# A change to a kernel

A Trainium2 kernel in Tile for eight cores. Each change is traced through the code before it is run; then its result is given, and at the end why.

## The inputs

From the reference program:

~~~python
D_MODEL = 2048
BATCH = 1
SEQ = 256
DEPTH = 1
A_W = D_MODEL // 2
A_GROUPS = 8
A_GW = A_W // A_GROUPS
CHUNK = 128
B_W = D_MODEL // 2
HY_ORDER = 2
HY_EMB = 33
HY_FW = 64
HY_MIN_DECAY = -math.log(1e-2) / 1.5
HY_MAX_DECAY = -math.log(1e-2) / 0.3
C_N = 64
C_W = D_MODEL // 2
C_H = C_W // C_N
W_LORA = 48
A_LORA = 48
V_LORA = 32
G_LORA = 128
N_DIR = 2
N_BRANCH = 3
C_IN = 3 * C_W + G_LORA + N_DIR * W_LORA + N_DIR * A_LORA
N_IN = 2 * A_W + 3 * B_W + C_IN + N_BRANCH * D_MODEL
D_FF = -(-8 * D_MODEL // (3 * 256)) * 256
RMS_EPS = 1e-6
LN_EPS = 1e-5
GN_EPS = 64e-5
kernel_name = 'hybrid_gmlp_hyena_rwkv7_bidir_encoder'
_first_inputs = setup_float32
_narrow_inputs = setup_float32
~~~

The reference program's inputs, by name, type and shape, before any split over the cores:

~~~text
x: bfloat16 [1, 256, 2048]
norm_mix_g: bfloat16 [1, 2048]
w_in: bfloat16 [1, 2048, 14656]
gm_ln_g: bfloat16 [1, 1024]
gm_ln_b: bfloat16 [1, 1024]
gm_ws: bfloat16 [1, 8, 128, 128]
gm_bs: bfloat16 [1, 8, 128]
hy_conv_w: bfloat16 [1, 3, 3072]
hy_conv_b: bfloat16 [1, 3072]
hy_w1: bfloat16 [1, 33, 64]
hy_b1: bfloat16 [1, 64]
hy_w2: bfloat16 [1, 64, 64]
hy_b2: bfloat16 [1, 64]
hy_w3: bfloat16 [1, 64, 64]
hy_b3: bfloat16 [1, 64]
hy_w4: bfloat16 [1, 64, 4096]
hy_freq: bfloat16 [1, 64]
hy_log_decay: bfloat16 [1, 2, 2, 1024]
hy_bias_d: bfloat16 [1, 2, 1024]
rw_mu_prev: bfloat16 [1, 3392]
rw_mu_next: bfloat16 [1, 3392]
rw_w0: bfloat16 [1, 2, 1024]
rw_w2: bfloat16 [1, 2, 48, 1024]
rw_a0: bfloat16 [1, 2, 1024]
rw_a2: bfloat16 [1, 2, 48, 1024]
rw_v0: bfloat16 [0, 1024]
rw_v1: bfloat16 [0, 1024, 32]
rw_v2: bfloat16 [0, 32, 1024]
rw_g2: bfloat16 [1, 128, 1024]
rw_k_k: bfloat16 [1, 1024]
rw_k_a: bfloat16 [1, 1024]
rw_r_k: bfloat16 [1, 16, 64]
rw_ln_g: bfloat16 [1, 1024]
rw_ln_b: bfloat16 [1, 1024]
w_branch_a: bfloat16 [1, 1024, 2048]
w_branch_b: bfloat16 [1, 1024, 2048]
w_branch_c: bfloat16 [1, 1024, 2048]
w_out: bfloat16 [1, 2048, 2048]
norm_ffn_g: bfloat16 [1, 2048]
w_ffn_gate: bfloat16 [1, 2048, 5632]
w_ffn_up: bfloat16 [1, 2048, 5632]
w_ffn_down: bfloat16 [1, 5632, 2048]
norm_final_g: bfloat16 [2048]
~~~

## The kernel

This version passes the check below. Parts that the changes do not touch are left out, as marked.

~~~python
import math
import numpy as np
import ml_dtypes
from concourse import bass, mybir
from concourse.kernels.custom_comms.mesh import tile_mesh_allgather_device
BF = mybir.dt.bfloat16
F32 = mybir.dt.float32
U16 = mybir.dt.uint16
AF = mybir.ActivationFunctionType
ALU = mybir.AluOpType
AX = mybir.AxisListType
GROUPS = [list(range(8))]
AG = "R p f -> S p R f"
T = 256
D = 2048
KT = 16
OFF_AU, OFF_AV = 0, 1024
OFF_B = 2048
OFF_C = OFF_B + 3072
OFF_LORA = OFF_C + 3072
OFF_G = OFF_C + 3392
FFC = 704
TWO_PI = 2.0 * math.pi
MAGIC = 1.5 * 2.0 ** 23
def input_shard_spec():
    ax = ("core_a", "core_b", "hbm")
    return {
# ... lines 28 to 40 left out
    }
def _bf(a):
    return np.ascontiguousarray(np.asarray(a, np.float64).astype(ml_dtypes.bfloat16))
def _constants():
    t = np.linspace(0.0, 1.0, T, dtype=np.float32)[:, None]
    bands = 16
# ... lines 47 to 51 left out
    th = 2.0 * math.pi * (n + 0.5) / (2 * T)
# ... lines 53 to 65 left out
    ident = np.eye(128)
# ... lines 67 to 69 left out
    hm = hb[:, ::64]
    cb = np.concatenate([ident, hb, np.ones((128, 128)), hm], 1)
    c32 = np.zeros((128, 8), np.float32)
# ... lines 73 to 75 left out
    c32[0, 2] = 0.0
# ... lines 77 to 81 left out
        c32=c32, id32=np.eye(128, dtype=np.float32), on32=np.ones((128, 128), np.float32),
    )
def kernel(tc, ins, outs, dbg=None):
    nc = tc.nc
    C = {k: nc.inline_tensor(v, name="c_" + k) for k, v in _constants().items()}
    pid_sp = nc.sync.partition_id()
    pid_act = nc.scalar.partition_id()
    w_in = ins["w_in"][0]
    TT, STT, TS = nc.vector.tensor_tensor, nc.vector.scalar_tensor_tensor, nc.vector.tensor_scalar
    act = nc.scalar.activation
    mm = nc.tensor.matmul
    out = outs[0][0]
    with tc.sbuf_pool(name="keep", bufs=1) as kp, \
# ... lines 95 to 98 left out
        def P(pool, shape, dt=F32, tag=None):
            return pool.tile(shape, dt, tag=tag or pool_tag[id(pool)], name="ps")
        pool_tag = {id(pmm): "mm", id(ptr): "tr", id(pwk): "wk", id(phy): "hy"}
        def S(shape, dt, name, **kw):
            return kp.tile(shape, dt, name=name, **kw)
        wb = {nm: S([128, 8, 256], BF, "wb_" + nm) for nm in "bac"}
        wo = S([128, KT, 256], BF, "wo")
        wgu = [S([128, 2, 4, FFC], BF, f"wgu{q}") for q in range(2)]
        with tc.sbuf_pool(name="wproj", bufs=1) as wp, tc.sbuf_pool(name="mid", bufs=1) as mp:
            def M_(shape, dt, name, **kw):
                return mp.tile(shape, dt, name=name, **kw)
            ip_cm = tc.sbuf_pool(name="init", bufs=1)
            ip = ip_cm.__enter__()
            def E(shape, dt, name, **kw):
                return ip.tile(shape, dt, name=name, **kw)
# ... lines 114 to 122 left out
            for j, nm in enumerate(("hy_b1", "hy_b2", "hy_b3", "hy_freq")):
                nc.scalar.dma_start(out=pkm[j:j + 1, :], in_=ins[nm][:])
            c32 = S([128, 8], F32, "c32")
            nc.gpsimd.dma_start(out=c32[:], in_=C["c32"][:])
            id32 = S([128, 128], F32, "id32")
            on32 = S([128, 128], F32, "on32")
            w2p = M_([96, 2, 128], BF, "w2p")
            a2p = M_([96, 2, 128], BF, "a2p")
            pk = E([32, 128], BF, "pk")
            nc.vector.memset(pk[:], 0.0)
            nc.vector.memset(w2p[:], 0.0)
            nc.vector.memset(a2p[:], 0.0)
            nc.vector.memset(on32[:], 1.0)
            LM = M_([128, 2, 4, 4, 128], BF, "LM")
            Lt = M_([128, 2, 4, 128], BF, "Lt")
            nc.vector.memset(LM[:], 0.0)
            nc.vector.memset(Lt[:], 0.0)
            featsT = E([33, T], F32, "featsT")
# ... lines 141 to 145 left out
            nc.gpsimd.dma_start(out=w2b[:, 1], in_=ins["hy_w3"][0])
            pid_pool = nc.gpsimd.partition_id()
            R_MUP, R_MUN, R_W0, R_A0, R_KK, R_KA, R_RK, R_CW, R_CB, R_FG = 0, 6, 12, 14, 16, 17, 18, 19, 28, 31
            pkf = E([2, 128], BF, "pkf")
            for nm, r0 in (("rw_mu_prev", R_MUP), ("rw_mu_next", R_MUN)):
                mu = ins[nm][0]
                nc.gpsimd.dma_start(out=pk[r0 + 4:r0 + 6, 0:96], in_=mu[3200:3392].rearrange("(s c) -> s c", s=2))
                nc.gpsimd.dma_start(
                    out=pk[r0:r0 + 3, :],
                    in_=mu[0:3072].rearrange("(s c) -> s c", s=3)[:, bass.ds(pid_pool * 128, 128)])
                nc.gpsimd.dma_start(out=pk[r0 + 3:r0 + 4, :], in_=mu[3072:3200].rearrange("(s c) -> s c", s=1))
            nc.gpsimd.dma_start(out=pk[R_W0:R_W0 + 2, :], in_=ins["rw_w0"][0])
            nc.gpsimd.dma_start(out=pk[R_A0:R_A0 + 2, :], in_=ins["rw_a0"][0])
            nc.gpsimd.dma_start(out=pk[R_KK:R_KK + 1, :], in_=ins["rw_k_k"][:])
            nc.gpsimd.dma_start(out=pk[R_KA:R_KA + 1, :], in_=ins["rw_k_a"][:])
            nc.gpsimd.dma_start(out=pk[R_RK:R_RK + 1, :], in_=ins["rw_r_k"].rearrange("o h c -> o (h c)"))
# ... lines 162 to 169 left out
            w4 = M_([64, 4, 128], BF, "w4")
            nc.gpsimd.dma_start(
                out=w4[:], in_=ins["hy_w4"][0].rearrange("k (s c) -> k s c", s=4)[:, :, bass.ds(pid_pool * 128, 128)])
            ld_bc = M_([128, 4, 128], BF, "ld_bc")
            nc.gpsimd.dma_start(
                out=ld_bc[:], in_=ins["hy_log_decay"][0].rearrange("d o c -> (d o) c").partition_broadcast(128))
            sk_bc = M_([128, 2, 128], BF, "sk_bc")
            nc.gpsimd.dma_start(out=sk_bc[:], in_=ins["hy_bias_d"][0].partition_broadcast(128))
            fwd = M_([128, 2, 2, T], BF, "fwd")
            inv = M_([128, 2, 3, T], BF, "inv")
            def wseg(name, off, width=128):
                t = wp.tile([128, KT, width], BF, name=name, tag=f"w{width}", bufs=5 if width == 128 else 2)
                nc.sync.dma_start(
                    out=t[:], in_=w_in[:, bass.ds(pid_sp * width + off, width)].rearrange("(k p) c -> p k c", p=128))
                return t
            wl = wp.tile([128, KT, 320], BF, name="wl")
            nc.sync.dma_start(out=wl[:], in_=w_in[:, OFF_LORA:OFF_LORA + 320].rearrange("(k p) c -> p k c", p=128))
            w_k = wseg("w_k", OFF_C + 1024)
            for t_, nm in ((w2p, "rw_w2"), (a2p, "rw_a2")):
                for d in range(2):
# ... lines 190 to 206 left out
            bs = M_([1, 128], BF, "bs")
            nc.sync.dma_start(out=bs[:], in_=ins["gm_bs"][0])
            vec = M_([128, 4, 128], BF, "vec")
            for j, nm in enumerate(("gm_ln_g", "gm_ln_b", "rw_ln_g", "rw_ln_b")):
                nc.gpsimd.dma_start(out=vec[:, j], in_=ins[nm][0].partition_broadcast(128))
            w_g = [None] * 3
            for b in (0, 1):
                w_g[b] = wseg(f"w_g{b}", OFF_G + 2048 * b, 256)
            gf_bc = S([128, 256], BF, "gf_bc")
            nc.gpsimd.dma_start(out=gf_bc[:], in_=ins["norm_final_g"][:].partition_broadcast(128))
            for nm in ("a", "b", "c"):
                nc.sync.dma_start(out=wb[nm][:], in_=ins["w_branch_" + nm][0].rearrange("(k p) c -> p k c", p=128))
            w_g[2] = wseg("w_g2", OFF_G + 4096, 256)
            nc.sync.dma_start(out=wo[:], in_=ins["w_out"][0].rearrange("(k p) c -> p k c", p=128))
            def load_gu(q):
                for i, nm in enumerate(("w_ffn_gate", "w_ffn_up")):
                    nc.sync.dma_start(out=wgu[q][:, i],
                                      in_=ins[nm][0].rearrange("(k p) c -> p k c", p=128)[:, 4 * q:4 * q + 4])
            load_gu(0)
            load_gu(1)
# ... lines 227 to 230 left out
            for tt in range(2):
                act(junk[:], x[:, tt], AF.Square, accum_out=ms[:, tt:tt + 1])
                TS(ms[:, tt:tt + 1], ms[:, tt:tt + 1], 1.0 / D, 1e-6, ALU.mult, ALU.add)
                nc.gpsimd.tensor_tensor(out=rs[:, tt:tt + 1], in0=ms[:, tt:tt + 1], in1=nhalf, op=ALU.pow)
                TS(x[:, tt], x[:, tt], rs[:, tt:tt + 1], None, ALU.mult)
            pgm = P(ptr, [128, 20], BF)
            nc.tensor.transpose(pgm[:, 0:16], pkg[:], ident[0:16, 0:16])
            nc.tensor.transpose(pgm[0:64, 16:20], pkm[:], ident[0:4, 0:4])
            gx = S([128, 16], F32, "gx")
# ... lines 240 to 284 left out
            ip_cm.__exit__(None, None, None)
            ep_cm = tc.sbuf_pool(name="work", bufs=1, reuse_waits="tile")
            ep = ep_cm.__enter__()
            def E(shape, dt, name, **kw):
                return ep.tile(shape, dt, name=name, **kw)
            def proj(wt, j=None):
                ps = P(pmm, [128, T])
                lo, w = (0, 128) if j is None else (j if isinstance(j, tuple) else (j * 128, 128))
                for k in range(KT):
                    mm(ps[0:w], lhsT=wt[:, k, lo:lo + w], rhs=hT[:, k], start=(k == 0), stop=(k == KT - 1))
                return ps
            pads = []
            def mix(ps, s_c, b_c, s_p, s_n, o, M=128):
                pd = E([128, T + 2], F32, "pad", bufs=3)
                nc.gpsimd.memset(pd[:, 0:T + 2:T + 1], 0.0)
                act(pd[0:M, 1:T + 1], ps[0:M], AF.Copy)
                t_ = E([128, T], F32, "mt", bufs=3)
                if b_c is None:
                    act(t_[0:M], ps[0:M], AF.Copy, scale=s_c[0:M])
                else:
                    act(t_[0:M], ps[0:M], AF.Identity, scale=s_c[0:M], bias=b_c[0:M])
                STT(t_[0:M], pd[0:M, 0:T], s_p[0:M], t_[0:M], ALU.mult, ALU.add)
                STT(o, pd[0:M, 2:T + 2], s_n[0:M], t_[0:M], ALU.mult, ALU.add)
            def cmix(ps, i, o, M=128):
                mix(ps, om[:, i:i + 1], None, pp[:, R_MUP + i:R_MUP + i + 1], pp[:, R_MUN + i:R_MUN + i + 1], o, M)
            wdT = E([96, T], BF, "wdT")
            cmix(proj(wl, (128, 96)), 4, wdT[:], 96)
            act(wdT[:], wdT[:], AF.Tanh)
            kT = E([128, T], BF, "kT")
            cmix(proj(w_k), 1, kT[:])
            sw = E([128, 2, T], F32, "sw")
            pw_ = P(pwk, [128, 2, T])
            for d in range(2):
                mm(pw_[:, d], lhsT=w2p[:, d], rhs=wdT[:], start=True, stop=True)
            for d in range(2):
                act(sw[:, d], pw_[:, d], AF.Tanh, scale=0.5, bias=hb0[:, d:d + 1])
            TS(sw[:], sw[:], 0.5, 0.5, ALU.mult, ALU.add)
            adT = E([96, T], BF, "adT")
            cmix(proj(wl, (224, 96)), 5, adT[:], 96)
            aT = E([128, 2, T], BF, "aT")
            pa_ = P(pwk, [128, 2, T])
            for d in range(2):
                mm(pa_[:, d], lhsT=a2p[:, d], rhs=adT[:], start=True, stop=True)
            for d in range(2):
                act(aT[:, d], pa_[:, d], AF.Tanh, scale=0.5, bias=hb0[:, 2 + d:3 + d])
            rT = E([128, T], BF, "rT")
            cmix(proj(w_r), 0, rT[:])
            vT = E([128, T], BF, "vT")
            cmix(proj(w_v), 2, vT[:])
# ... lines 334 to 353 left out
            bT = E([128, 2, T], BF, "bT")
# ... lines 355 to 369 left out
            DEC = math.exp(-0.5)
# ... lines 371 to 379 left out
            AR = E([128, 2, 2, 2, 128], BF, "AR")
            BK = E([128, 2, 2, 2, 128], BF, "BK")
# ... lines 382 to 402 left out
            for g in range(2):
                for d in range(2):
                    th = g if d == 0 else 1 - g
                    for h in range(2):
                        q = slice(h * 64, h * 64 + 64)
                        pl = P(pwk, [128, 2, 2, 128])
                        rhs = AR[q, d, th].rearrange("p a t -> p (a t)")
                        for i in range(2):
                            mm(pl[:, i].rearrange("p a t -> p (a t)"), lhsT=BK[q, d, th, i], rhs=rhs, start=True, stop=True)
                        m2 = mk[:, 2 * d:2 * d + 2].rearrange("p (o a) t -> p o (a t)", o=1).to_broadcast([128, 2, 256])
                        nc.vector.copy_predicated(
                            LM[:, g, 2 * d + h].rearrange("p (o a) t -> p o (a t)", o=2), m2, pl[:].rearrange("p o a t -> p o (a t)"))
                for d in range(2):
                    th = g if d == 0 else 1 - g
                    for h in range(2):
                        q = slice(h * 64, h * 64 + 64)
                        pl = P(pwk, [128, 128])
                        mm(pl[:], lhsT=AR[q, d, th, 0], rhs=BK[q, d, th, 0], start=True, stop=True)
                        nc.vector.copy_predicated(Lt[:, g, 2 * d + h], mk[:, 2 - 2 * d], pl[:])
            gdT = E([128, T], BF, "gdT")
            cmix(proj(wl, (0, 128)), 3, gdT[:])
            act(gdT[:], gdT[:], AF.Tanh, scale=0.5)
            TS(gdT[:], gdT[:], 0.5, 0.5, ALU.mult, ALU.add)
            pg = P(phy, [128, 2, 128])
            for th in range(2):
                mm(pg[:, th], lhsT=gdT[:, th * 128:(th + 1) * 128], rhs=g2[:], start=True, stop=True)
            kds = E([128, T], BF, "kds")
            nc.gpsimd.tensor_tensor(out=kds[:], in0=kd[:, 0], in1=kd[:, 1], op=ALU.add)
            rr = E([128, T], BF, "rr", tag="rr")
            STT(rr[:], rT[:], pp[:, R_RK:R_RK + 1], kds[:], ALU.mult, ALU.mult)
            pbn = P(phy, [128, 2, 2])
            for th in range(2):
                mm(pbn[:, th], lhsT=rr[:, th * 128:(th + 1) * 128], rhs=hm, start=True, stop=True)
            bon = E([128, 2, 2], F32, "bon")
            nc.vector.tensor_copy(bon[:], pbn[:])
            G1 = E([128, 2, 128], F32, "G1")
            G2 = E([128, 2, 128], F32, "G2")
            TT(G1[:], pg[:], vec[:, 2].unsqueeze(1).to_broadcast([128, 2, 128]), ALU.mult)
            for th in range(2):
                for h in range(2):
                    q = slice(h * 64, h * 64 + 64)
                    STT(G2[:, th, q], vt[:, th, q], bon[:, th, h:h + 1], vec[:, 3, q], ALU.mult, ALU.add)
            TT(G2[:], pg[:], G2[:], ALU.mult)
            def th_of(g, d):
                return g if d == 0 else 1 - g
            R, Pk, Qk = [], [], []
            for g in range(2):
                W = 1 + g
                pr = P(pwk, [128, 2, W, 128])
                for d in range(2):
                    th = th_of(g, d)
                    for h in range(2):
                        c = 2 * d + h
                        mm(pr[:, d, 0, h * 64:h * 64 + 64], lhsT=LM[:, g, c, 2], rhs=vt[:, th, h * 64:h * 64 + 64], start=True, stop=True)
# ... lines 457 to 463 left out
            for lv in range(7):
                for g in range(2):
                    W = 1 + g
# ... lines 467 to 479 left out
                    pr = P(phy, [128, 2, W, 128])
                    for c in range(4):
                        q = slice(c % 2 * 64, c % 2 * 64 + 64)
                        mm(pr[:, c // 2, :, q], lhsT=Qk[g][:, c], rhs=R[g][:, c // 2, :, q], start=True, stop=True)
                    r_ = E([128, 2, W, 128], BF, f"R{g}", bufs=2)
                    TT(r_[:], pr[:], R[g][:], ALU.add)
# ... lines 486 to 504 left out
            WT = E([128, 2, 128], BF, "WT")
# ... lines 506 to 509 left out
            U = E([128, 2, 128], BF, "U")
            TT(U[:], pu[:], R[1][:, :, 0], ALU.add)
            Us.append(U[:])
            py = P(pwk, [128, 2, 2, 64])
# ... lines 514 to 587 left out
            eld = E([128, 512], F32, "eld")
            act(eld[:], ld_bc[:].rearrange("p a b -> p (a b)"), AF.Exp)
# ... lines 590 to 592 left out
            for tt in range(2):
                dec = E([128, 512], F32, "dec")
                act(dec[:], eld[:], AF.Exp, scale=c32[:, tt:tt + 1])
                hp_ = P(phy, [128, 512])
                mm(hp_[:], lhsT=z[:, tt * 128:(tt + 1) * 128], rhs=w4[:].rearrange("k a b -> k (a b)"), start=True, stop=True)
                TT(hx[:, tt], hp_[:], dec[:], ALU.mult)
# ... lines 599 to 607 left out
            for ri in range(2):
# ... lines 609 to 612 left out
                for ft in range(2):
                    TT(Hs[:, :, ri, ft, :], hq[:, ft].rearrange("p (o c) -> p o c", o=2), hsum[:].rearrange("p (o c) -> p o c", o=2), ALU.mult)
                    if ri == 0:
                        nc.gpsimd.tensor_tensor(out=Hs[:, :, ri, ft, :], in0=Hs[:, :, ri, ft, :], in1=sk_bc[:], op=ALU.add)
            def hmix(wt, i, o):
                mix(proj(wt), pp[:, R_CW + 3 + i:R_CW + 4 + i], pp[:, R_CB + i:R_CB + i + 1],
                    pp[:, R_CW + i:R_CW + i + 1], pp[:, R_CW + 6 + i:R_CW + 7 + i], o)
# ... lines 620 to 624 left out
            hmix(w_h2, 1, h2T[:])
            def tomaj(src, name):
                p_ = P(ptr, [128, 2, 128], BF)
                for th in range(2):
                    nc.tensor.transpose(p_[:, th], src[:, th * 128:(th + 1) * 128], ident)
                o = E([128, 2, 128], BF, name)
                act(o[:], p_[:], AF.Copy)
                return o
# ... lines 633 to 675 left out
        with tc.sbuf_pool(name="late", bufs=1, reuse_waits="tile") as lp:
            def Lx(shape, dt, name, **kw):
                return lp.tile(shape, dt, name=name, **kw)
            wgu += [Lx([128, 2, 4, FFC], BF, f"wgu{q}") for q in range(2, 4)]
            load_gu(2)
            load_gu(3)
# ... lines 682 to 686 left out
            for r in range(8):
                nc.sync.dma_start(out=wd_[:, r, 0:5], in_=wdv[r, 0:640].rearrange("(j p) c -> p j c", p=128))
            nc.sync.dma_start(out=wd_[0:64, :, 5], in_=wdv[:, 640:704].rearrange("r p c -> p r c"))
            mg = Lx([128, 2, T], BF, "mg")
            acc = Lx([128, 2, T], F32, "acc")
            for bi, (nm, b, ya_) in enumerate((("a", 0, ya_all), ("b", 1, yb_all), ("c", 2, yc_all))):
# ... lines 693 to 702 left out
            mg_all = Lx([128, 8, 2 * T], BF, "mg_all")
            tile_mesh_allgather_device(tc, mg_all[:], mg[:].rearrange("p a t -> p (a t)"), AG, replica_groups=GROUPS)
# ... lines 705 to 712 left out
            payf = Lx([128, T + 2], F32, "pay")
            pay = payf[:].bitcast(BF)
            for j in range(2):
                ps = P(pmm, [128, T])
                for k in range(KT):
                    mm(ps[:], lhsT=wo[:, k, j * 128:(j + 1) * 128], rhs=mg_all[:, k // 2, (k % 2) * T:(k % 2 + 1) * T], start=(k == 0), stop=(k == KT - 1))
                STT(x2T[:, j], ps[:], 0.5, xsT[:, j], ALU.mult, ALU.add)
                TS(pay[:, j * T:(j + 1) * T], x2T[:, j], pp[:, R_FG + j:R_FG + j + 1], None, ALU.mult)
                act(x2q[:, j], x2T[:, j], AF.Square)
            pss = P(phy, [128, 2])
# ... lines 723 to 725 left out
            nc.vector.tensor_copy(payf[:, T:T + 2], pss[:])
            h2f = Lx([128, 8, T + 2], F32, "h2")
            h2 = h2f[:].bitcast(BF)
            tile_mesh_allgather_device(tc, h2f[:], payf[:], AG, replica_groups=GROUPS)
            s2 = Lx([128, 2], F32, "s2")
            nc.vector.tensor_reduce(s2[:], h2f[:, :, T:T + 2].rearrange("p r f -> p f r"), AX.X, ALU.add)
# ... lines 732 to 743 left out
            for m in range(6):
                M = 128 if m < 5 else 64
                ps = P(pwk, [128, 2, T])
                for i in range(2):
                    for k in range(KT):
                        mm(ps[0:M, i], lhsT=wgu[k // 4][:, i, k % 4, m * 128:m * 128 + M], rhs=h2[:, k // 2, (k % 2) * T:(k % 2 + 1) * T], start=(k == 0), stop=(k == KT - 1))
# ... lines 750 to 762 left out
            for tt in range(2):
# ... lines 764 to 766 left out
                for m in range(6):
                    M = 128 if m < 5 else 64
                    for r in range(8):
                        mm(ps[:], lhsT=ac_all[m][0:M, r, tt * 128:(tt + 1) * 128], rhs=wd_[0:M, r, m], start=False, stop=(m == 5 and r == 7), skip_group_check=True)
# ... lines 771 to 788 left out
~~~

## The check

Each version is built for the chip and then run in the instruction-level simulator with its race detector on. The run must end, and the outputs must be finite and agree with the reference within bounds. A version can fail by a data race, a semaphore race, a deadlock, NaN or inf, wrong values, a read of memory that it has not written, or a refusal by the build. The simulator fills memory that was never written with NaN and refuses most reads of bytes that still belong to an earlier tile. Tile gives a tile its slot at its first write; tiles of one tag take their slots in the order in which the code first writes them, while other ready work may be reordered; a deadlock over slots is found when the kernel is built.

## Change 1, to the kernel above

~~~diff
--- before.py
+++ after.py
@@ -1,4 +1,5 @@
 import math
+from contextlib import nullcontext
 import numpy as np
 import ml_dtypes
 from concourse import bass, mybir
@@ -103,7 +104,12 @@
             return kp.tile(shape, dt, name=name, **kw)
         wb = {nm: S([128, 8, 256], BF, "wb_" + nm) for nm in "bac"}
         wo = S([128, KT, 256], BF, "wo")
-        wgu = [S([128, 2, 4, FFC], BF, f"wgu{q}") for q in range(2)]
+        bulk_q = []
+        def bulk(inst):
+            if len(bulk_q) >= 3:
+                tc.add_manual_dep(inst.ins, bulk_q[-3].ins.name, mybir.DependencyInfo(
+                    mybir.DependencyClass.Sync, mybir.DependencyReason.DATA), reason="bulk")
+            bulk_q.append(inst)
         with tc.sbuf_pool(name="wproj", bufs=1) as wp, tc.sbuf_pool(name="mid", bufs=1) as mp:
             def M_(shape, dt, name, **kw):
                 return mp.tile(shape, dt, name=name, **kw)
@@ -122,21 +128,33 @@
             pkm = E([4, 64], BF, "pkm")
             for j, nm in enumerate(("hy_b1", "hy_b2", "hy_b3", "hy_freq")):
                 nc.scalar.dma_start(out=pkm[j:j + 1, :], in_=ins[nm][:])
+            pk = E([32, 128], BF, "pk")
+            nc.vector.memset(pk[:], 0.0)
+            R_MUP, R_MUN, R_W0, R_A0, R_KK, R_KA, R_RK, R_CW, R_CB, R_FG = 0, 6, 12, 14, 16, 17, 18, 19, 28, 31
+            for nm, r0 in (("rw_mu_prev", R_MUP), ("rw_mu_next", R_MUN)):
+                mu = ins[nm][0]
+                nc.sync.dma_start(out=pk[r0 + 4:r0 + 6, 0:96], in_=mu[3200:3392].rearrange("(s c) -> s c", s=2))
+                nc.sync.dma_start(
+                    out=pk[r0:r0 + 3, :],
+                    in_=mu[0:3072].rearrange("(s c) -> s c", s=3)[:, bass.ds(pid_sp * 128, 128)])
+                nc.sync.dma_start(out=pk[r0 + 3:r0 + 4, :], in_=mu[3072:3200].rearrange("(s c) -> s c", s=1))
+            nc.scalar.dma_start(out=pk[R_W0:R_W0 + 2, :], in_=ins["rw_w0"][0])
+            nc.scalar.dma_start(out=pk[R_A0:R_A0 + 2, :], in_=ins["rw_a0"][0])
+            nc.scalar.dma_start(out=pk[R_KK:R_KK + 1, :], in_=ins["rw_k_k"][:])
+            nc.scalar.dma_start(out=pk[R_KA:R_KA + 1, :], in_=ins["rw_k_a"][:])
+            nc.scalar.dma_start(out=pk[R_RK:R_RK + 1, :], in_=ins["rw_r_k"].rearrange("o h c -> o (h c)"))
             c32 = S([128, 8], F32, "c32")
             nc.gpsimd.dma_start(out=c32[:], in_=C["c32"][:])
             id32 = S([128, 128], F32, "id32")
             on32 = S([128, 128], F32, "on32")
             w2p = M_([96, 2, 128], BF, "w2p")
             a2p = M_([96, 2, 128], BF, "a2p")
-            pk = E([32, 128], BF, "pk")
-            nc.vector.memset(pk[:], 0.0)
             nc.vector.memset(w2p[:], 0.0)
             nc.vector.memset(a2p[:], 0.0)
             nc.vector.memset(on32[:], 1.0)
             LM = M_([128, 2, 4, 4, 128], BF, "LM")
             Lt = M_([128, 2, 4, 128], BF, "Lt")
             nc.vector.memset(LM[:], 0.0)
-            nc.vector.memset(Lt[:], 0.0)
             featsT = E([33, T], F32, "featsT")
             nc.gpsimd.dma_start(out=featsT[:], in_=C["featsT"][:])
             w1b = E([33, 64], BF, "w1b")
@@ -145,20 +163,7 @@
             nc.gpsimd.dma_start(out=w2b[:, 0], in_=ins["hy_w2"][0])
             nc.gpsimd.dma_start(out=w2b[:, 1], in_=ins["hy_w3"][0])
             pid_pool = nc.gpsimd.partition_id()
-            R_MUP, R_MUN, R_W0, R_A0, R_KK, R_KA, R_RK, R_CW, R_CB, R_FG = 0, 6, 12, 14, 16, 17, 18, 19, 28, 31
             pkf = E([2, 128], BF, "pkf")
-            for nm, r0 in (("rw_mu_prev", R_MUP), ("rw_mu_next", R_MUN)):
-                mu = ins[nm][0]
-                nc.gpsimd.dma_start(out=pk[r0 + 4:r0 + 6, 0:96], in_=mu[3200:3392].rearrange("(s c) -> s c", s=2))
-                nc.gpsimd.dma_start(
-                    out=pk[r0:r0 + 3, :],
-                    in_=mu[0:3072].rearrange("(s c) -> s c", s=3)[:, bass.ds(pid_pool * 128, 128)])
-                nc.gpsimd.dma_start(out=pk[r0 + 3:r0 + 4, :], in_=mu[3072:3200].rearrange("(s c) -> s c", s=1))
-            nc.gpsimd.dma_start(out=pk[R_W0:R_W0 + 2, :], in_=ins["rw_w0"][0])
-            nc.gpsimd.dma_start(out=pk[R_A0:R_A0 + 2, :], in_=ins["rw_a0"][0])
-            nc.gpsimd.dma_start(out=pk[R_KK:R_KK + 1, :], in_=ins["rw_k_k"][:])
-            nc.gpsimd.dma_start(out=pk[R_KA:R_KA + 1, :], in_=ins["rw_k_a"][:])
-            nc.gpsimd.dma_start(out=pk[R_RK:R_RK + 1, :], in_=ins["rw_r_k"].rearrange("o h c -> o (h c)"))
             for j in range(3):
                 nc.gpsimd.dma_start(
                     out=pk[R_CW + 3 * j:R_CW + 3 * j + 3, :],
@@ -167,23 +172,15 @@
                 out=pk[R_CB:R_CB + 3, :],
                 in_=ins["hy_conv_b"][0].rearrange("(s c) -> s c", s=3)[:, bass.ds(pid_pool * 128, 128)])
             nc.gpsimd.dma_start(out=pkf[:], in_=ins["norm_ffn_g"][0].rearrange("(s c) -> s c", s=2))
-            w4 = M_([64, 4, 128], BF, "w4")
-            nc.gpsimd.dma_start(
-                out=w4[:], in_=ins["hy_w4"][0].rearrange("k (s c) -> k s c", s=4)[:, :, bass.ds(pid_pool * 128, 128)])
-            ld_bc = M_([128, 4, 128], BF, "ld_bc")
-            nc.gpsimd.dma_start(
-                out=ld_bc[:], in_=ins["hy_log_decay"][0].rearrange("d o c -> (d o) c").partition_broadcast(128))
-            sk_bc = M_([128, 2, 128], BF, "sk_bc")
-            nc.gpsimd.dma_start(out=sk_bc[:], in_=ins["hy_bias_d"][0].partition_broadcast(128))
             fwd = M_([128, 2, 2, T], BF, "fwd")
             inv = M_([128, 2, 3, T], BF, "inv")
             def wseg(name, off, width=128):
-                t = wp.tile([128, KT, width], BF, name=name, tag=f"w{width}", bufs=5 if width == 128 else 2)
-                nc.sync.dma_start(
-                    out=t[:], in_=w_in[:, bass.ds(pid_sp * width + off, width)].rearrange("(k p) c -> p k c", p=128))
+                t = wp.tile([128, KT, width], BF, name=name, tag=f"w{width}", bufs=6 if width == 128 else 3)
+                bulk(nc.sync.dma_start(
+                    out=t[:], in_=w_in[:, bass.ds(pid_sp * width + off, width)].rearrange("(k p) c -> p k c", p=128)))
                 return t
             wl = wp.tile([128, KT, 320], BF, name="wl")
-            nc.sync.dma_start(out=wl[:], in_=w_in[:, OFF_LORA:OFF_LORA + 320].rearrange("(k p) c -> p k c", p=128))
+            bulk(nc.sync.dma_start(out=wl[:], in_=w_in[:, OFF_LORA:OFF_LORA + 320].rearrange("(k p) c -> p k c", p=128)))
             w_k = wseg("w_k", OFF_C + 1024)
             for t_, nm in ((w2p, "rw_w2"), (a2p, "rw_a2")):
                 for d in range(2):
@@ -206,24 +203,13 @@
             nc.sync.dma_start(out=ws[:], in_=ins["gm_ws"][0, 0])
             bs = M_([1, 128], BF, "bs")
             nc.sync.dma_start(out=bs[:], in_=ins["gm_bs"][0])
-            vec = M_([128, 4, 128], BF, "vec")
-            for j, nm in enumerate(("gm_ln_g", "gm_ln_b", "rw_ln_g", "rw_ln_b")):
-                nc.gpsimd.dma_start(out=vec[:, j], in_=ins[nm][0].partition_broadcast(128))
             w_g = [None] * 3
             for b in (0, 1):
                 w_g[b] = wseg(f"w_g{b}", OFF_G + 2048 * b, 256)
-            gf_bc = S([128, 256], BF, "gf_bc")
-            nc.gpsimd.dma_start(out=gf_bc[:], in_=ins["norm_final_g"][:].partition_broadcast(128))
+            w_g[2] = wseg("w_g2", OFF_G + 4096, 256)
             for nm in ("a", "b", "c"):
-                nc.sync.dma_start(out=wb[nm][:], in_=ins["w_branch_" + nm][0].rearrange("(k p) c -> p k c", p=128))
-            w_g[2] = wseg("w_g2", OFF_G + 4096, 256)
-            nc.sync.dma_start(out=wo[:], in_=ins["w_out"][0].rearrange("(k p) c -> p k c", p=128))
-            def load_gu(q):
-                for i, nm in enumerate(("w_ffn_gate", "w_ffn_up")):
-                    nc.sync.dma_start(out=wgu[q][:, i],
-                                      in_=ins[nm][0].rearrange("(k p) c -> p k c", p=128)[:, 4 * q:4 * q + 4])
-            load_gu(0)
-            load_gu(1)
+                bulk(nc.sync.dma_start(out=wb[nm][:], in_=ins["w_branch_" + nm][0].rearrange("(k p) c -> p k c", p=128)))
+            bulk(nc.sync.dma_start(out=wo[:], in_=ins["w_out"][0].rearrange("(k p) c -> p k c", p=128)))
             junk = E([128, D], BF, "junk")
             ms = E([128, 2], F32, "ms")
             rs = E([128, 2], F32, "rs")
@@ -233,6 +219,19 @@
                 TS(ms[:, tt:tt + 1], ms[:, tt:tt + 1], 1.0 / D, 1e-6, ALU.mult, ALU.add)
                 nc.gpsimd.tensor_tensor(out=rs[:, tt:tt + 1], in0=ms[:, tt:tt + 1], in1=nhalf, op=ALU.pow)
                 TS(x[:, tt], x[:, tt], rs[:, tt:tt + 1], None, ALU.mult)
+            w4 = M_([64, 4, 128], BF, "w4")
+            nc.gpsimd.dma_start(
+                out=w4[:], in_=ins["hy_w4"][0].rearrange("k (s c) -> k s c", s=4)[:, :, bass.ds(pid_pool * 128, 128)])
+            ld_bc = M_([128, 4, 128], BF, "ld_bc")
+            nc.gpsimd.dma_start(
+                out=ld_bc[:], in_=ins["hy_log_decay"][0].rearrange("d o c -> (d o) c").partition_broadcast(128))
+            sk_bc = M_([128, 2, 128], BF, "sk_bc")
+            nc.gpsimd.dma_start(out=sk_bc[:], in_=ins["hy_bias_d"][0].partition_broadcast(128))
+            vec = M_([128, 4, 128], BF, "vec")
+            for j, nm in enumerate(("gm_ln_g", "gm_ln_b", "rw_ln_g", "rw_ln_b")):
+                nc.gpsimd.dma_start(out=vec[:, j], in_=ins[nm][0].partition_broadcast(128))
+            gf_bc = S([128, 256], BF, "gf_bc")
+            nc.gpsimd.dma_start(out=gf_bc[:], in_=ins["norm_final_g"][:].partition_broadcast(128))
             pgm = P(ptr, [128, 20], BF)
             nc.tensor.transpose(pgm[:, 0:16], pkg[:], ident[0:16, 0:16])
             nc.tensor.transpose(pgm[0:64, 16:20], pkm[:], ident[0:4, 0:4])
@@ -312,25 +311,6 @@
             act(wdT[:], wdT[:], AF.Tanh)
             kT = E([128, T], BF, "kT")
             cmix(proj(w_k), 1, kT[:])
-            sw = E([128, 2, T], F32, "sw")
-            pw_ = P(pwk, [128, 2, T])
-            for d in range(2):
-                mm(pw_[:, d], lhsT=w2p[:, d], rhs=wdT[:], start=True, stop=True)
-            for d in range(2):
-                act(sw[:, d], pw_[:, d], AF.Tanh, scale=0.5, bias=hb0[:, d:d + 1])
-            TS(sw[:], sw[:], 0.5, 0.5, ALU.mult, ALU.add)
-            adT = E([96, T], BF, "adT")
-            cmix(proj(wl, (224, 96)), 5, adT[:], 96)
-            aT = E([128, 2, T], BF, "aT")
-            pa_ = P(pwk, [128, 2, T])
-            for d in range(2):
-                mm(pa_[:, d], lhsT=a2p[:, d], rhs=adT[:], start=True, stop=True)
-            for d in range(2):
-                act(aT[:, d], pa_[:, d], AF.Tanh, scale=0.5, bias=hb0[:, 2 + d:3 + d])
-            rT = E([128, T], BF, "rT")
-            cmix(proj(w_r), 0, rT[:])
-            vT = E([128, T], BF, "vT")
-            cmix(proj(w_v), 2, vT[:])
             kkr = E([128, T], BF, "kkr")
             TS(kkr[:], kT[:], pp[:, R_KK:R_KK + 1], None, ALU.mult)
             ksq = E([128, T], BF, "ksq", tag="rr")
@@ -351,6 +331,30 @@
             STT(kkm[:], prn[:], -1.0, kkr[:], ALU.mult, ALU.mult)
             kkh = E([128, T], BF, "kkh")
             TS(kkh[:], kkm[:], -0.5, None, ALU.mult)
+            sw = E([128, 2, T], F32, "sw")
+            pw_ = P(pwk, [128, 2, T])
+            for d in range(2):
+                mm(pw_[:, d], lhsT=w2p[:, d], rhs=wdT[:], start=True, stop=True)
+            for d in range(2):
+                act(sw[:, d], pw_[:, d], AF.Tanh, scale=0.5, bias=hb0[:, d:d + 1])
+            TS(sw[:], sw[:], 0.5, 0.5, ALU.mult, ALU.add)
+            eld = E([128, 512], F32, "eld")
+            act(eld[:], ld_bc[:].rearrange("p a b -> p (a b)"), AF.Exp)
+            dec = E([128, 2, 512], F32, "dec")
+            for tt in range(2):
+                act(dec[:, tt], eld[:], AF.Exp, scale=c32[:, tt:tt + 1])
+            adT = E([96, T], BF, "adT")
+            cmix(proj(wl, (224, 96)), 5, adT[:], 96)
+            aT = E([128, 2, T], BF, "aT")
+            pa_ = P(pwk, [128, 2, T])
+            for d in range(2):
+                mm(pa_[:, d], lhsT=a2p[:, d], rhs=adT[:], start=True, stop=True)
+            for d in range(2):
+                act(aT[:, d], pa_[:, d], AF.Tanh, scale=0.5, bias=hb0[:, 2 + d:3 + d])
+            rT = E([128, T], BF, "rT")
+            cmix(proj(w_r), 0, rT[:])
+            vT = E([128, T], BF, "vT")
+            cmix(proj(w_v), 2, vT[:])
             bT = E([128, 2, T], BF, "bT")
             kd = E([128, 2, T], BF, "kd")
             for d in range(2):
@@ -400,60 +404,31 @@
                 for i in range(2):
                     nc.tensor.transpose(pb[:, d, i], BK[:, d, d, i], ident)
             act(bkt[:], pb[:], AF.Copy)
-            for g in range(2):
+            def th_of(g, d):
+                return g if d == 0 else 1 - g
+            def side(g, i):
                 for d in range(2):
-                    th = g if d == 0 else 1 - g
+                    th = th_of(g, d)
+                    pl = P(pwk, [128, 4, 128])
                     for h in range(2):
                         q = slice(h * 64, h * 64 + 64)
-                        pl = P(pwk, [128, 2, 2, 128])
-                        rhs = AR[q, d, th].rearrange("p a t -> p (a t)")
-                        for i in range(2):
-                            mm(pl[:, i].rearrange("p a t -> p (a t)"), lhsT=BK[q, d, th, i], rhs=rhs, start=True, stop=True)
-                        m2 = mk[:, 2 * d:2 * d + 2].rearrange("p (o a) t -> p o (a t)", o=1).to_broadcast([128, 2, 256])
-                        nc.vector.copy_predicated(
-                            LM[:, g, 2 * d + h].rearrange("p (o a) t -> p o (a t)", o=2), m2, pl[:].rearrange("p o a t -> p o (a t)"))
-                for d in range(2):
-                    th = g if d == 0 else 1 - g
-                    for h in range(2):
-                        q = slice(h * 64, h * 64 + 64)
-                        pl = P(pwk, [128, 128])
-                        mm(pl[:], lhsT=AR[q, d, th, 0], rhs=BK[q, d, th, 0], start=True, stop=True)
-                        nc.vector.copy_predicated(Lt[:, g, 2 * d + h], mk[:, 2 - 2 * d], pl[:])
-            gdT = E([128, T], BF, "gdT")
-            cmix(proj(wl, (0, 128)), 3, gdT[:])
-            act(gdT[:], gdT[:], AF.Tanh, scale=0.5)
-            TS(gdT[:], gdT[:], 0.5, 0.5, ALU.mult, ALU.add)
-            pg = P(phy, [128, 2, 128])
-            for th in range(2):
-                mm(pg[:, th], lhsT=gdT[:, th * 128:(th + 1) * 128], rhs=g2[:], start=True, stop=True)
-            kds = E([128, T], BF, "kds")
-            nc.gpsimd.tensor_tensor(out=kds[:], in0=kd[:, 0], in1=kd[:, 1], op=ALU.add)
-            rr = E([128, T], BF, "rr", tag="rr")
-            STT(rr[:], rT[:], pp[:, R_RK:R_RK + 1], kds[:], ALU.mult, ALU.mult)
-            pbn = P(phy, [128, 2, 2])
-            for th in range(2):
-                mm(pbn[:, th], lhsT=rr[:, th * 128:(th + 1) * 128], rhs=hm, start=True, stop=True)
-            bon = E([128, 2, 2], F32, "bon")
-            nc.vector.tensor_copy(bon[:], pbn[:])
-            G1 = E([128, 2, 128], F32, "G1")
-            G2 = E([128, 2, 128], F32, "G2")
-            TT(G1[:], pg[:], vec[:, 2].unsqueeze(1).to_broadcast([128, 2, 128]), ALU.mult)
-            for th in range(2):
-                for h in range(2):
-                    q = slice(h * 64, h * 64 + 64)
-                    STT(G2[:, th, q], vt[:, th, q], bon[:, th, h:h + 1], vec[:, 3, q], ALU.mult, ALU.add)
-            TT(G2[:], pg[:], G2[:], ALU.mult)
-            def th_of(g, d):
-                return g if d == 0 else 1 - g
+                        for o in range(2):
+                            mm(pl[:, 2 * h + o], lhsT=BK[q, d, th, o], rhs=AR[q, d, th, i], start=True, stop=True)
+                    lm = LM[:, g, 2 * d:2 * d + 2].rearrange("p h (o i) t -> p (h o) i t", i=2)[:, :, i]
+                    nc.vector.copy_predicated(lm, mk[:, 2 * d + i].unsqueeze(1).to_broadcast([128, 4, 128]), pl[:])
             R, Pk, Qk = [], [], []
             for g in range(2):
+                side(g, 0)
+                plt = P(ptr, [128, 4, 128], BF)
+                for c in range(4):
+                    nc.tensor.transpose(plt[:, c], LM[:, g, c, 0], ident)
+                act(Lt[:, g], plt[:], AF.Copy)
                 W = 1 + g
                 pr = P(pwk, [128, 2, W, 128])
                 for d in range(2):
                     th = th_of(g, d)
                     for h in range(2):
-                        c = 2 * d + h
-                        mm(pr[:, d, 0, h * 64:h * 64 + 64], lhsT=LM[:, g, c, 2], rhs=vt[:, th, h * 64:h * 64 + 64], start=True, stop=True)
+                        mm(pr[:, d, 0, h * 64:h * 64 + 64], lhsT=LM[:, g, 2 * d + h, 2], rhs=vt[:, th, h * 64:h * 64 + 64], start=True, stop=True)
                     if g == 1:
                         mm(pr[:, d, 1], lhsT=AR[:, d, th, 0], rhs=ident, start=True, stop=True)
                 r_ = E([128, 2, W, 128], BF, f"R{g}", bufs=2)
@@ -462,6 +437,8 @@
                 Pk.append(Lt[:, g])
                 Qk.append(LM[:, g, :, 0])
             for lv in range(7):
+                if lv in (3, 4):
+                    side(lv - 3, 1)
                 for g in range(2):
                     W = 1 + g
                     Pn = Qn = None
@@ -477,12 +454,18 @@
                             mm(pn[:, c], lhsT=Qk[g][:, c], rhs=Pk[g][:, c], start=True, stop=True)
                         Pn = E([128, 4, 128], BF, f"Pn{g}", bufs=2)
                         nc.vector.tensor_copy(Pn[:], pn[:])
-                    pr = P(phy, [128, 2, W, 128])
+                    pr = P(pwk, [128, 2, W, 128])
+                    if g == 1:
+                        for d in range(2):
+                            mm(pr[:, d].rearrange("p w i -> p (w i)"), lhsT=ident, rhs=R[g][:, d].rearrange("p w i -> p (w i)"), start=True, stop=False, skip_group_check=True)
                     for c in range(4):
                         q = slice(c % 2 * 64, c % 2 * 64 + 64)
-                        mm(pr[:, c // 2, :, q], lhsT=Qk[g][:, c], rhs=R[g][:, c // 2, :, q], start=True, stop=True)
+                        mm(pr[:, c // 2, :, q], lhsT=Qk[g][:, c], rhs=R[g][:, c // 2, :, q], start=(g == 0), stop=True, skip_group_check=True)
                     r_ = E([128, 2, W, 128], BF, f"R{g}", bufs=2)
-                    TT(r_[:], pr[:], R[g][:], ALU.add)
+                    if g == 0:
+                        TT(r_[:], pr[:], R[g][:], ALU.add)
+                    else:
+                        act(r_[:], pr[:], AF.Copy)
                     R[g], Pk[g], Qk[g] = r_, Pn, Qn
                     if lv == 6 and g == 0:
                         Us = [r_[:, :, 0]]
@@ -510,6 +493,30 @@
             U = E([128, 2, 128], BF, "U")
             TT(U[:], pu[:], R[1][:, :, 0], ALU.add)
             Us.append(U[:])
+            gdT = E([128, T], BF, "gdT")
+            cmix(proj(wl, (0, 128)), 3, gdT[:])
+            act(gdT[:], gdT[:], AF.Tanh, scale=0.5)
+            TS(gdT[:], gdT[:], 0.5, 0.5, ALU.mult, ALU.add)
+            pg = P(phy, [128, 2, 128])
+            for th in range(2):
+                mm(pg[:, th], lhsT=gdT[:, th * 128:(th + 1) * 128], rhs=g2[:], start=True, stop=True)
+            kds = E([128, T], BF, "kds")
+            nc.gpsimd.tensor_tensor(out=kds[:], in0=kd[:, 0], in1=kd[:, 1], op=ALU.add)
+            rr = E([128, T], BF, "rr", tag="rr")
+            STT(rr[:], rT[:], pp[:, R_RK:R_RK + 1], kds[:], ALU.mult, ALU.mult)
+            pbn = P(phy, [128, 2, 2])
+            for th in range(2):
+                mm(pbn[:, th], lhsT=rr[:, th * 128:(th + 1) * 128], rhs=hm, start=True, stop=True)
+            bon = E([128, 2, 2], F32, "bon")
+            nc.vector.tensor_copy(bon[:], pbn[:])
+            G1 = E([128, 2, 128], F32, "G1")
+            G2 = E([128, 2, 128], F32, "G2")
+            TT(G1[:], pg[:], vec[:, 2].unsqueeze(1).to_broadcast([128, 2, 128]), ALU.mult)
+            for th in range(2):
+                for h in range(2):
+                    q = slice(h * 64, h * 64 + 64)
+                    STT(G2[:, th, q], vt[:, th, q], bon[:, th, h:h + 1], vec[:, 3, q], ALU.mult, ALU.add)
+            TT(G2[:], pg[:], G2[:], ALU.mult)
             py = P(pwk, [128, 2, 2, 64])
             for th in range(2):
                 d1 = 1 - th
@@ -585,17 +592,13 @@
             TT(ya[:], psg[:].rearrange("p a t -> p (a t)"), uT[:], ALU.mult)
             ya_all = S([128, 8, T], BF, "ya_all")
             tile_mesh_allgather_device(tc, ya_all[:], ya[:], AG, replica_groups=GROUPS)
-            eld = E([128, 512], F32, "eld")
-            act(eld[:], ld_bc[:].rearrange("p a b -> p (a b)"), AF.Exp)
             hx = E([128, 2, 512], F32, "hx")
             habs = E([128, 2, 512], BF, "habs")
             hpm = E([128, 2, 2, 256], BF, "hpm")
             for tt in range(2):
-                dec = E([128, 512], F32, "dec")
-                act(dec[:], eld[:], AF.Exp, scale=c32[:, tt:tt + 1])
                 hp_ = P(phy, [128, 512])
                 mm(hp_[:], lhsT=z[:, tt * 128:(tt + 1) * 128], rhs=w4[:].rearrange("k a b -> k (a b)"), start=True, stop=True)
-                TT(hx[:, tt], hp_[:], dec[:], ALU.mult)
+                TT(hx[:, tt], hp_[:], dec[:, tt], ALU.mult)
                 act(habs[:, tt], hx[:, tt], AF.Abs)
                 STT(hpm[:, tt, 0], hx[:, tt, 256:512], c32[:, 2 + tt:3 + tt], hx[:, tt, 0:256], ALU.mult, ALU.add)
                 nc.gpsimd.tensor_tensor(out=hpm[:, tt, 1], in0=hx[:, tt, 0:256], in1=hx[:, tt, 256:512], op=ALU.subtract)
@@ -676,19 +679,22 @@
         with tc.sbuf_pool(name="late", bufs=1, reuse_waits="tile") as lp:
             def Lx(shape, dt, name, **kw):
                 return lp.tile(shape, dt, name=name, **kw)
-            wgu += [Lx([128, 2, 4, FFC], BF, f"wgu{q}") for q in range(2, 4)]
-            load_gu(2)
-            load_gu(3)
+            PC = ((0, 256), (256, 256), (512, 192))
+            wgu = [Lx([128, 2, KT, w], BF, f"wgu{q}") for q, (_, w) in enumerate(PC)]
+            for q, (c0, w) in enumerate(PC):
+                for i, nm in enumerate(("w_ffn_gate", "w_ffn_up")):
+                    bulk(nc.sync.dma_start(out=wgu[q][:, i], in_=ins[nm][0].rearrange("(k p) c -> p k c", p=128)[:, :, c0:c0 + w]))
             xs = Lx([128, 2, 256], BF, "xs")
             nc.sync.dma_start(
                 out=xs[:], in_=ins["x"][0].rearrange("(a p) c -> p a c", p=128)[:, :, bass.ds(pid_sp * 256, 256)])
             wd_ = Lx([128, 8, 6, 256], BF, "wd_")
             wdv = ins["w_ffn_down"][0].rearrange("(r f) c -> r f c", r=8)
             for r in range(8):
-                nc.sync.dma_start(out=wd_[:, r, 0:5], in_=wdv[r, 0:640].rearrange("(j p) c -> p j c", p=128))
-            nc.sync.dma_start(out=wd_[0:64, :, 5], in_=wdv[:, 640:704].rearrange("r p c -> p r c"))
+                bulk(nc.sync.dma_start(out=wd_[:, r, 0:5], in_=wdv[r, 0:640].rearrange("(j p) c -> p j c", p=128)))
+            bulk(nc.sync.dma_start(out=wd_[0:64, :, 5], in_=wdv[:, 640:704].rearrange("r p c -> p r c")))
             mg = Lx([128, 2, T], BF, "mg")
             acc = Lx([128, 2, T], F32, "acc")
+            mg_all = [Lx([128, 8, T], BF, f"mg_all{j}") for j in range(2)]
             for bi, (nm, b, ya_) in enumerate((("a", 0, ya_all), ("b", 1, yb_all), ("c", 2, yc_all))):
                 for j in range(2):
                     ps = P(pmm, [128, T])
@@ -700,8 +706,8 @@
                         tmp = Lx([128, T], F32, "tmpm", bufs=2)
                         STT(tmp[:], gt[:, b, j], 1.0, ps[:], ALU.add, ALU.mult)
                         TT(acc[:, j] if bi == 1 else mg[:, j], acc[:, j], tmp[:], ALU.add)
-            mg_all = Lx([128, 8, 2 * T], BF, "mg_all")
-            tile_mesh_allgather_device(tc, mg_all[:], mg[:].rearrange("p a t -> p (a t)"), AG, replica_groups=GROUPS)
+                    if bi == 2:
+                        tile_mesh_allgather_device(tc, mg_all[j][:], mg[:, j], AG, replica_groups=GROUPS)
             xsT = Lx([128, 2, T], F32, "xsT")
             for j in range(2):
                 pt = P(ptr, [128, T], BF)
@@ -710,25 +716,31 @@
                 nc.vector.tensor_copy(xsT[:, j], pt[:])
             x2T = Lx([128, 2, T], F32, "x2T")
             x2q = Lx([128, 2, T], BF, "x2q")
-            payf = Lx([128, T + 2], F32, "pay")
-            pay = payf[:].bitcast(BF)
+            pay0 = Lx([128, T], BF, "pay0")
+            pay1f = Lx([128, T // 2 + 2], F32, "pay1")
+            pay = [pay0[:], pay1f[:, 0:T // 2].bitcast(BF)]
+            h20 = Lx([128, 8, T], BF, "h20")
+            h21f = Lx([128, 8, T // 2 + 2], F32, "h21")
+            h2 = [h20[:], h21f[:].bitcast(BF)]
+            pwo = [P(pwk, [128, T]) for _ in range(2)]
+            for jk in range(2):
+                for j in range(2):
+                    for r in range(8):
+                        mm(pwo[j][:], lhsT=wo[:, 2 * r + jk, j * 128:(j + 1) * 128], rhs=mg_all[jk][:, r], start=(jk == 0 and r == 0), stop=(jk == 1 and r == 7))
             for j in range(2):
-                ps = P(pmm, [128, T])
-                for k in range(KT):
-                    mm(ps[:], lhsT=wo[:, k, j * 128:(j + 1) * 128], rhs=mg_all[:, k // 2, (k % 2) * T:(k % 2 + 1) * T], start=(k == 0), stop=(k == KT - 1))
-                STT(x2T[:, j], ps[:], 0.5, xsT[:, j], ALU.mult, ALU.add)
-                TS(pay[:, j * T:(j + 1) * T], x2T[:, j], pp[:, R_FG + j:R_FG + j + 1], None, ALU.mult)
+                STT(x2T[:, j], pwo[j][:], 0.5, xsT[:, j], ALU.mult, ALU.add)
+                TS(pay[j], x2T[:, j], pp[:, R_FG + j:R_FG + j + 1], None, ALU.mult)
                 act(x2q[:, j], x2T[:, j], AF.Square)
+                if j == 0:
+                    tile_mesh_allgather_device(tc, h20[:], pay0[:], AG, replica_groups=GROUPS)
             pss = P(phy, [128, 2])
             for tt in range(2):
                 for j in range(2):
                     mm(pss[:, tt:tt + 1], lhsT=x2q[:, j, tt * 128:(tt + 1) * 128], rhs=ones[:, 0:1], start=(j == 0), stop=(j == 1))
-            nc.vector.tensor_copy(payf[:, T:T + 2], pss[:])
-            h2f = Lx([128, 8, T + 2], F32, "h2")
-            h2 = h2f[:].bitcast(BF)
-            tile_mesh_allgather_device(tc, h2f[:], payf[:], AG, replica_groups=GROUPS)
+            nc.vector.tensor_copy(pay1f[:, T // 2:T // 2 + 2], pss[:])
+            tile_mesh_allgather_device(tc, h21f[:], pay1f[:], AG, replica_groups=GROUPS)
             s2 = Lx([128, 2], F32, "s2")
-            nc.vector.tensor_reduce(s2[:], h2f[:, :, T:T + 2].rearrange("p r f -> p f r"), AX.X, ALU.add)
+            nc.vector.tensor_reduce(s2[:], h21f[:, :, T // 2:T // 2 + 2].rearrange("p r f -> p f r"), AX.X, ALU.add)
             TS(s2[:], s2[:], 1.0 / D, 1e-6, ALU.mult, ALU.add)
             r2 = Lx([128, 2], F32, "r2")
             nc.gpsimd.tensor_tensor(out=r2[:], in0=s2[:], in1=nhalf.to_broadcast([128, 2]), op=ALU.pow)
@@ -744,9 +756,11 @@
             for m in range(6):
                 M = 128 if m < 5 else 64
                 ps = P(pwk, [128, 2, T])
-                for i in range(2):
-                    for k in range(KT):
-                        mm(ps[0:M, i], lhsT=wgu[k // 4][:, i, k % 4, m * 128:m * 128 + M], rhs=h2[:, k // 2, (k % 2) * T:(k % 2 + 1) * T], start=(k == 0), stop=(k == KT - 1))
+                wq, mo = wgu[m // 2], (m % 2) * 128
+                order = [(jk, i) for jk in range(2) for i in range(2)] if m == 0 else [(jk, i) for i in range(2) for jk in range(2)]
+                for jk, i in order:
+                    for r in range(8):
+                        mm(ps[0:M, i], lhsT=wq[:, i, 2 * r + jk, mo:mo + M], rhs=h2[jk][:, r, 0:T], start=(jk == 0 and r == 0), stop=(jk == 1 and r == 7), skip_group_check=True)
                 gu = Lx([128, 2, T], F32, "gu", bufs=2)
                 TT(gu[0:M], ps[0:M], rbc[0:M].unsqueeze(1).to_broadcast([M, 2, T]), ALU.mult)
                 sg = Lx([128, T], F32, "sg", bufs=2)
@@ -760,14 +774,17 @@
                 ac_all.append(aa)
             pf = Lx([128, 2, 8, 130], F32, "pf")
             of = Lx([128, 2, D], BF, "of")
+            prev_down = None
             for tt in range(2):
                 ps = P(pmm, [128, 256])
                 for j in range(2):
                     mm(ps[:, j * 128:(j + 1) * 128], lhsT=x2T[:, j, tt * 128:(tt + 1) * 128], rhs=id32[:], start=(j == 0), stop=False, skip_group_check=True)
-                for m in range(6):
+                cm = nullcontext() if prev_down is None else tc.issue_after(prev_down.ins)
+                with cm:
+                  for m in range(6):
                     M = 128 if m < 5 else 64
                     for r in range(8):
-                        mm(ps[:], lhsT=ac_all[m][0:M, r, tt * 128:(tt + 1) * 128], rhs=wd_[0:M, r, m], start=False, stop=(m == 5 and r == 7), skip_group_check=True)
+                        prev_down = mm(ps[:], lhsT=ac_all[m][0:M, r, tt * 128:(tt + 1) * 128], rhs=wd_[0:M, r, m], start=False, stop=(m == 5 and r == 7), skip_group_check=True)
                 py_ = Lx([128, 130], F32, "pyf", bufs=2)
                 nc.vector.memset(py_[:, 128:130], 0.0)
                 jk = Lx([128, 256], F32, "jk", bufs=2)
~~~

### Trace

1. Hunks in diff order.
 - Import of `nullcontext`; `wgu` leaves the keep pool; `bulk` chains each large DMA to the third one before it.
 - `pk` and most of its loads move earlier, the moved loads onto sync and scalar queues; the `Lt` memset goes.
 - `w4`, `ld_bc`, `sk_bc`, `vec`, `gf_bc` loads move after the norm loop; tag w128 goes from 5 to 6 slots, w256 from 2 to 3.
 - The `sw`, `aT`, `rT`, `vT` block moves behind `kkh`; `eld` and `dec` are computed there, `dec` as [128, 2, 512].
 - `side(g, i)` replaces the LM and Lt products; Lt becomes a transpose of LM slot 0.
 - The level loop puts `pr` in pwk; for g=1 an identity matmul adds R inside PSUM.
 - The gdT to G2 block moves after U.
 - Late pool: `wgu` in three column pieces, `mg_all`, `pay` and `h2` split in halves, four gathers for two, `pwo` pair, new FFN matmul order, `issue_after` in the down product.

2. `bulk`: is the edge backwards or cyclic? `tc.add_manual_dep(inst.ins, bulk_q[-3].ins.name, ...)` names the newer instruction as from and the older as to. The fourth bulk load waits for the first, the fifth for the second, and the last `wd_` piece for one three before it. All edges point to earlier loads. A w128 tile beyond the sixth waits for a release of a first-six tile, whose consumer is an earlier projection that needs no later bulk load. No cycle is visible; the left-out loads use `wseg` in an order not printed.

3. Space. Keep loses two tiles of 2·4·704·2 = 11264 bytes, 22528 in all. wproj gains 4096 + 8192 = 12288 and `dec` gains 2048, so that phase shrinks. In the late phase `wgu` is 2·16·704·2 = 45056 instead of 22528, cancelling the keep saving. `mg_all` stays 8192, and `h20` plus `h21f` is 4096 + 4160 = 8256, the old `h2`. Growth is negligible.

4. `pk`: who writes the rows before the transpose reads them? `memset(pk)` comes first, then the DMA rows 0-5, 6-11, 12-18 by the new queues and rows 19-30 by gpsimd. `pid_sp` is defined at the top, and `pid_pool` still precedes the gpsimd loads. The moved `w4`, `ld_bc`, `sk_bc`, `vec`, `gf_bc` are loaded before their printed readers. Names survive.

5. `side`: does slot order match? Old slot 2·i + a held BK[i] against AR[a], masked by mk[2d + a]. New: `pl[:, 2 * h + o]` holds BK[o] against AR[i], and `p h (o i) t -> p (h o) i t` at i writes slots i and 2+i. h stride is 512 elements and o stride 256, so (h o) is one uniform step of 256. For d=1, h=1, o=1, i=0 the target is c=3, slot 2, the old K slot. The mask index is 2d+i. `pl` is 4·128·4 = 2048 bytes, one bank; each product is complete on its own, so repeated starts harm nothing.

6. Lt without memset: `act(Lt[:, g], plt[:], AF.Copy)` writes all four blocks, and each `plt` block is a transpose of LM slot 0. The old Lt was the AR·BK product with swapped operands under mask 2-2d, which is that transpose if the masks are transposes of each other (`mk` itself is left out). `side(g,0)` writes slot 0 first, and slots 1 and 3 come at lv 3 and 4, before the output products after U. This holds.

7. Level loop, g=1. W = 2, so `pr` is [128, 2, 2, 128] fp32 = 2048 bytes, one bank, all four quadrants. Trace lv=0:
 - d=0: `mm(pr[:, d]..., lhsT=ident, rhs=R[g][:, d]..., start=True, stop=False, skip_group_check=True)` writes columns 0-255. Bits of 0-255 set.
 - d=1: the same line, `start=True`, writes columns 256-511.
 What does the second start do to columns 0-255? The Trainium skill's PSUM page says a first_mm matmul clears the written bits over the whole 2 KiB bank on the quadrants written, not just its output, and leaves data alone. Bits after it: 0-255 clear, 256-511 set.
 - c=0: `mm(pr[:, c // 2, :, q], ..., start=(g == 0), ...)` has start False and targets d=0, columns 0-63 and 128-191. Bits clear, so it overwrites: R is lost.
 - c=1: columns 64-127 and 192-255, likewise overwritten.
 - c=2, c=3: the d=1 half, bits set, so they add as intended.
 TensorE writes land in issue order; reordering the two identity products would merely move the loss to the other half. An interleaving that finishes c=0 and c=1 before the d=1 identity could escape, but the code writes both identities first.

8. Consequence. Then `act(r_[:], pr[:], AF.Copy)` stores Q·R for d=0, not R + Q·R. At lv=3 the same loss repeats, and at lv=6 again. The product of Q powers 1, 2, 4, ..., 64 is L to the 127th applied to R, nearly zero for a strictly triangular 128 matrix, where the full inverse applied to R was wanted. All values remain finite and all bytes of `pr` are written. So U and WT for d=0 of group 1 are badly wrong, with no error raised, since `skip_group_check=True` turns off the group check. For g=0 the start is True for each c and the add stays on VectorE, so that half is right.

9. Is the pattern elsewhere? FFN, m=0: `ps` is [128, 2, 256] fp32 = one bank, `order` = (0,0), (0,1), (1,0), (1,1). (0,0) r=0 starts on columns 0-255; after r=7 half a gate sum stands there. (0,1) r=0 starts on columns 256-511 and clears the bank. (1,0) r=0 has start False and finds clear bits in 0-255, so it overwrites; r=1 to 7 add. The gate rows 0-127 of each core keep only the odd-k half. (1,1) adds correctly. For m=1 to 5 the order finishes i=0 before i=1 starts, so these are right. A second independent fault of the same kind.

10. The down product, by contrast, uses `start=(j == 0)` for two column halves, so its j=1 write meets clear bits and overwrites properly. `pwo` is two separate tiles, two banks, one start each: nothing is cleared across them.

11. Payload halves. `pay1f[:, 0:T // 2].bitcast(BF)` gives 256 bf16; sums sit in fp32 columns 128-129. `h21f` bitcast is [128, 8, 260], and `h2[jk][:, r, 0:T]` stays inside 256. `wo[:, 2 * r + jk]` pairs with rank r, half jk, as k // 2 and k % 2 did. `wgu[m // 2]` at offset (m % 2)·128: m=5 gives piece 2, columns 128-191, 64 wide. Indices agree.

12. `issue_after(prev_down.ins)`: edges run from tt=1's products to the last product of tt=0, same engine, backward in time. No cycle. The gathers' internals are not printed.

13. Weighing. No printed line produces a refusal, a race or an unwritten read. Two certain faults change numbers: the bank-wide clear by the second identity start in the level loop, met first, and that by the second start at m=0 in the FFN. Both give finite values far from the reference. The forecast is wrong values.

Verdict before the run: it gives wrong values (chance of passing: 5 in 100).

### Result

The version failed with a data race.

~~~text
concourse.bass_interp.WorkerRaceCondition: Worker process crashed during simulation: 1 (exit code 1), 2 (exit code 1), 3 (exit code 1), 4 (exit code 1), 5 (exit code 1), 6 (exit code 1), 7 (exit code 1), 8 (exit code 1)
Worker 1 raised bass_rust.PsumBankConflict: PSUM bank conflict (core 0): PE WRITE(ps_578) and the earlier PE WRITE(ps_578) both use PSUM bank 3, partitions 0-31, and nothing orders them: the earlier instruction is PE instruction #361 and engine PE is only synchronized with PE instructions through #289. PSUM collision: two Tensor Engine matmuls from different row tiles (stationary operands at SBUF partitions 0 and 64, tiling mode 64x128) write the same PSUM bank quadrant (partitions 0-127 and 0-127) without ordering. The PE array runs different row tiles of one tiling mode concurrently; on trn2 [cut]
Prior Instruction I-580 :  PE Matmult out=[dt.float32@ps_578_set+128:[[512, 128], [1, 128]]] in=[dt.bfloat16@AR_556_set:[[1024, 64], [1, 128]], dt.bfloat16@BK_557_set+128:[[1024, 64], [1, 128]]] start_tensor_calc=True stop_tensor_calc=True tile_size=(64, 128) tile_position=(0, 0) ldweights=False  layer=timed_kernel
Current Instruction I-581 :  PE Matmult out=[dt.float32@ps_578_set+256:[[512, 128], [1, 128]]] in=[dt.bfloat16@AR_556_set+65536:[[1024, 64], [1, 128]], dt.bfloat16@BK_557_set+65536:[[1024, 64], [1, 128]]] start_tensor_calc=True stop_tensor_calc=True tile_size=(64, 128) tile_position=(64, 0) ldweights=False  layer=timed_kernel
Prior Instruction Traceback:
File "kernel.py", line 421, in kernel
side(g, 0)
File "kernel.py", line 416, in side
mm(pl[:, 2 * h + o], lhsT=BK[q, d, th, o], rhs=AR[q, d, th, i], start=True, stop=True)
~~~

## Trying a fix

The message reports two unordered Tensor Engine writes to `ps_578` in PSUM bank 3. I-580, at +128, is the `h=0, o=1` product with operands from partition 0. I-581, at +256, is `h=1, o=0` with operands from partition 64. Instruction #361 is the earlier write; PE is synchronized only through #289. In `side`, the change puts both `h` halves into one `pl`, whereas the old code took a tile per `h`. Queue order does not separate row tiles, so both write one bank at once. Each `h` needs its own bank; a private `pl` inside the `h` loop supplies it without a wait. No other printed place mixes row tiles 0 and 64. Steps 7 and 9 name two hidden bank-wide clears, mended together with it.

~~~diff
--- before.py
+++ after.py
@@ -410,11 +410,11 @@
                 for d in range(2):
                     th = th_of(g, d)
-                    pl = P(pwk, [128, 4, 128])
                     for h in range(2):
                         q = slice(h * 64, h * 64 + 64)
+                        pl = P(pwk, [128, 2, 128])
                         for o in range(2):
-                            mm(pl[:, 2 * h + o], lhsT=BK[q, d, th, o], rhs=AR[q, d, th, i], start=True, stop=True)
-                    lm = LM[:, g, 2 * d:2 * d + 2].rearrange("p h (o i) t -> p (h o) i t", i=2)[:, :, i]
-                    nc.vector.copy_predicated(lm, mk[:, 2 * d + i].unsqueeze(1).to_broadcast([128, 4, 128]), pl[:])
+                            mm(pl[:, o], lhsT=BK[q, d, th, o], rhs=AR[q, d, th, i], start=True, stop=True)
+                        lm = LM[:, g, 2 * d + h].rearrange("p (o i) t -> p o i t", i=2)[:, :, i]
+                        nc.vector.copy_predicated(lm, mk[:, 2 * d + i].unsqueeze(1).to_broadcast([128, 2, 128]), pl[:])
             R, Pk, Qk = [], [], []
             for g in range(2):
@@ -457,6 +457,5 @@
                     pr = P(pwk, [128, 2, W, 128])
                     if g == 1:
-                        for d in range(2):
-                            mm(pr[:, d].rearrange("p w i -> p (w i)"), lhsT=ident, rhs=R[g][:, d].rearrange("p w i -> p (w i)"), start=True, stop=False, skip_group_check=True)
+                        mm(pr[:].rearrange("p d w i -> p (d w i)"), lhsT=ident, rhs=R[g][:].rearrange("p d w i -> p (d w i)"), start=True, stop=False, skip_group_check=True)
                     for c in range(4):
                         q = slice(c % 2 * 64, c % 2 * 64 + 64)
@@ -761,5 +760,5 @@
                 for jk, i in order:
                     for r in range(8):
-                        mm(ps[0:M, i], lhsT=wq[:, i, 2 * r + jk, mo:mo + M], rhs=h2[jk][:, r, 0:T], start=(jk == 0 and r == 0), stop=(jk == 1 and r == 7), skip_group_check=True)
+                        mm(ps[0:M, i], lhsT=wq[:, i, 2 * r + jk, mo:mo + M], rhs=h2[jk][:, r, 0:T], start=(jk == 0 and r == 0 and (m > 0 or i == 0)), stop=(jk == 1 and r == 7), skip_group_check=True)
                 gu = Lx([128, 2, T], F32, "gu", bufs=2)
                 TT(gu[0:M], ps[0:M], rbc[0:M].unsqueeze(1).to_broadcast([M, 2, T]), ALU.mult)
~~~

Each `pl` now receives operands from only one row half, so the reported pair uses separate banks. One 512-column identity product loads R after a single clear, and at `m == 0` the second half starts on cleared bits and overwrites. Calls of `side` take four `pl` tiles instead of two, each released after its masked copy, so a slot deadlock is unlikely. Remaining risk: the split gathers and reordered loads, whose simulation never finished. Chance of passing: 73 in 100.

The patched version passed the check.

The pass confirms that a `pl` per `h` removes the reported race, although the patched version was not run on a chip. It cures the fault without making either product of the reported pair wait for the other. It gives up part of the merging: each call of `side` makes four masked copies instead of two. The single identity product and the `m == 0` start test passed with it, but no run tested either alone.

## Why change 1 failed

The deciding rule is on the Trainium skill's PSUM page: different row tiles may not write one bank at the same time, and software must order them, because they run concurrently. Before the change, each `pl` met one row tile only. The hazard is real on trn2: the skill measured error 1004 for such pairs from 4 fp32 columns up, and each product here has 128. This kernel was not run on a chip.

The trace in hindsight. Step 5 went wrong. It checked the column order and the masks in `side`, then closed with "one bank; each product is complete on its own, so repeated starts harm nothing". That settles the written bits only. It did not follow `q` into `lhsT=BK[q, d, th, o]`. The hunk shows `pl` moving from inside `for h` to outside it, which was enough to find the hazard.

Step 13's "No printed line produces a refusal, a race or an unwritten read" is therefore false, and its forecast of wrong values missed the kind of failure.

The findings of steps 7 and 9, the bank-wide clears at g=1 and at m=0, follow from the PSUM page, but the failing run stopped before it could show wrong values from them. The patched version has neither: one identity product covers both halves of `pr`, and at `m == 0` only the first half starts the bank. It passed with all the repairs together, so neither finding was tested by itself.

To carry over. When matmuls on operand slices at different start partitions are gathered into one PSUM tile, check the row tile of each: writes from different row tiles of one tiling mode into the same 32-partition quadrants of one bank need separate tiles or explicit ordering, even where their columns are disjoint.
